# A change to a kernel

A Trainium2 kernel in raw Bass. Each change is traced through the code before it is run; then its result is given, and at the end why.

## The inputs

From the reference program:

~~~python
D_MODEL = 2048
BATCH = 1
SEQ = 256
DEPTH = 1
RMS_EPS = 1e-6
ROPE_THETA = 10000.0
MIX_WIDTH = D_MODEL
HG_WIDTH = MIX_WIDTH // 2
HG_DK = 128
HG_DV = 128
HG_HEADS = HG_WIDTH // HG_DV
HG_CHUNK = 64
NSA_WIDTH = MIX_WIDTH - HG_WIDTH
NSA_DH = 64
NSA_HEADS = NSA_WIDTH // NSA_DH
NSA_KV = 2
NSA_REP = NSA_HEADS // NSA_KV
CMP_LEN = 32
CMP_STRIDE = 16
CMP_HIDDEN = 256
SEL_LEN = 64
SEL_TOP = 16
WINDOW = 512
Q_BLOCK = 128
MEM_LEN = 256
X_HEADS = 4
X_DH = 128
D_FF = ((8 * D_MODEL // 3) + 255) // 256 * 256
IN_SIZES = (HG_HEADS * HG_DK, HG_HEADS * HG_DK, HG_WIDTH, HG_WIDTH,
            NSA_WIDTH,
            NSA_KV * NSA_DH, NSA_KV * NSA_DH,
            NSA_KV * NSA_DH, NSA_KV * NSA_DH,
            NSA_KV * NSA_DH, NSA_KV * NSA_DH,
            NSA_HEADS * 3)
D_IN = sum(IN_SIZES)
kernel_name = "hybrid_hgrn2_nsa_macaron_layer"
~~~

The reference program's inputs, by name, type and shape:

~~~text
x: float32 [1, 256, 2048]
mem: float32 [1, 256, 2048]
positions: int32 [1, 256]
ffn1_norm: float32 [1, 2048]
ffn1_w_gate: float32 [1, 2048, 5632]
ffn1_w_up: float32 [1, 2048, 5632]
ffn1_w_down: float32 [1, 5632, 2048]
mix_norm: float32 [1, 2048]
w_in: float32 [1, 2048, 5936]
hgrn_lb_logits: float32 [2, 1024]
hgrn_out_norm: float32 [1, 1024]
nsa_cmp_pe: float32 [1, 32, 64]
nsa_cmp_k_w1: float32 [1, 2048, 256]
nsa_cmp_k_w2: float32 [1, 256, 64]
nsa_cmp_v_w1: float32 [1, 2048, 256]
nsa_cmp_v_w2: float32 [1, 256, 64]
w_out: float32 [1, 2048, 2048]
xattn_norm: float32 [1, 2048]
mem_norm: float32 [1, 2048]
xattn_wq: float32 [1, 2048, 512]
xattn_wk: float32 [1, 2048, 512]
xattn_wv: float32 [1, 2048, 512]
xattn_wo: float32 [1, 512, 2048]
ffn2_norm: float32 [1, 2048]
ffn2_w_gate: float32 [1, 2048, 5632]
ffn2_w_up: float32 [1, 2048, 5632]
ffn2_w_down: float32 [1, 5632, 2048]
final_norm: float32 [2048]
~~~

## The kernel

This version passes the check below. Parts that the changes do not touch are left out, as marked.

~~~python
from contextlib import ExitStack
import concourse.bass as bass
from concourse import mybir
P = 128
F32 = mybir.dt.float32
F32R = mybir.dt.float32r
I32 = mybir.dt.int32
U8 = mybir.dt.uint8
ALU = mybir.AluOpType
ACT = mybir.ActivationFunctionType
AX_X = mybir.AxisListType.X
D = 2048
SEQ = 256
NT = SEQ // P
MEM = 256
EPS = 1e-6
D_FF = 5632
HG_HEADS, HG_D = 8, 128
HG_W = HG_HEADS * HG_D
NSA_HEADS, NSA_KV, DH = 16, 2, 64
REP = NSA_HEADS // NSA_KV
CMP_LEN, CMP_STRIDE, CMP_HIDDEN = 32, 16, 256
N_CMP = (SEQ - CMP_LEN) // CMP_STRIDE + 1
CPAD = 16
X_HEADS, X_DH = 4, 128
D_IN = 4 * HG_W + NSA_HEADS * DH + 6 * NSA_KV * DH + NSA_HEADS * 3
C_NSA = 4 * HG_W
C_KV = NSA_HEADS * DH
C_GATE = C_KV + 6 * NSA_KV * DH
W_NSA = C_GATE + NSA_HEADS * 3
NEG = -1e30
TWO_PI = 6.283185307179586
PI_A = 6.28125
PI_B = 0.00193500518798828125
PI_C = TWO_PI - PI_A - PI_B
ROUND = 12582912.0
NW = 512
KT_U = 2
SLOTS = 4
KD = D // P
KF = D_FF // P
U_G = KD // KT_U
U_D = KF // KT_U
FF_CHUNKS = D_FF // NW
D_CHUNKS = D // NW
IN_GROUPS = ([(C_NSA + C_KV, NW), (C_NSA + C_KV + NW, D_IN - C_NSA - C_KV - NW),
              (C_NSA, NW), (C_NSA + NW, NW)]
             + [(c, NW) for c in (1024, 1536, 0, 512, 2048, 2560, 3072, 3584)])
U_MEMK = 0
U_MEMV = U_MEMK + U_G
U_GU1 = U_MEMV + U_G
U_DN1 = U_GU1 + 2 * U_G * FF_CHUNKS
U_IN = U_DN1 + U_D * D_CHUNKS
CMP = -1
MID = ([(g, j) for g in range(5) for j in range(U_G)] + [(5, j) for j in range(6)]
       + [(CMP, j) for j in range(U_G)] + [(5, j) for j in range(6, U_G)]
       + [(g, j) for g in range(6, len(IN_GROUPS)) for j in range(U_G)])
OUT_ORDER = (6, 7, 4, 5, 0, 1, 2, 3)
U_CMP = U_IN + MID.index((CMP, 0))
U_OUT = U_IN + len(MID)
FILL_ROPE, FILL_ROPED, FILL_Q, FILL_K, FILL_CMP = 1, 2, 2, 2, U_G
FILL_HID, FILL_KV, FILL_SC, FILL_PC = 2, 2, 2, 4
_LEFT = (len(MID) - 4 * U_G - 8 * FILL_ROPE - FILL_ROPED - FILL_Q - FILL_K - FILL_CMP - FILL_HID - FILL_KV - FILL_SC
         - FILL_PC)
SLOTS_U, SLOTS_ALL = 22, 36
ITEM_UNITS = [_LEFT * (i + 1) // SLOTS_U - _LEFT * i // SLOTS_U for i in range(SLOTS_U)]
HG_STEPS = 3 + 2 * 7
assert U_IN + 4 * U_G + 8 * FILL_ROPE + FILL_ROPED + FILL_Q + FILL_K == U_CMP
U_XQ = U_OUT + U_G * D_CHUNKS
U_XO = U_XQ + U_G
U_XOG = X_HEADS // KT_U
U_GU2 = U_XO + U_XOG * D_CHUNKS
U_DN2 = U_GU2 + 2 * U_G * FF_CHUNKS
U_END = U_DN2 + U_D * D_CHUNKS
B_MEM = 0
B_X = B_MEM + 4
B_KX = B_X + 4
B_H1 = B_KX + 1
B_MIXN = B_H1 + FF_CHUNKS
B_MIX = B_MIXN + 4
B_XAN = B_MIX + 4
B_F2N = B_XAN + 4
B_H2 = B_F2N + 4
V_F1, V_MIX, V_XA, V_MEM, V_F2, V_LB, V_PE, V_HG = 0, 16, 32, 48, 64, 80, 96, 112
V_ROWS = 120
N_MEM, N_F1, N_MIX, N_XA, N_F2, N_FIN = range(6)
LEVELS = [1, 2, 4, 8, 16, 32, 64]
def layer_program(nc, a, c, out):
    with ExitStack() as ctx:
        def sem(name):
            return ctx.enter_context(nc.semaphore(name))
        arena = ctx.enter_context(nc.sbuf_tensor("arena", [P, 206 * 1024], U8))
        base = (nc.sbuf_base - 206 * 1024 + 63) // 64 * 64
        at = [base]
        def put(name, shape, dt, size=4):
            n = size
            for s in shape[1:]:
                n *= s
            t = nc.alloc_sbuf_tensor_at(name, shape, dt, offset=at[0])
            at[0] += (n + 31) // 32 * 32
            return t
        x = put("x", [P, NT, D], F32)
        at_xT = [at[0]]
        xT_hi = put("xT_hi", [P, KD, SEQ], F32R)
        xT_lo = put("xT_lo", [P, KD, SEQ], F32R)
        xt_end = at[0]
        w_raw = put("w_raw", [P, SLOTS, KT_U, NW], F32)
        w_hi = put("w_hi", [P, SLOTS, KT_U, NW], F32R)
        w_lo = put("w_lo", [P, SLOTS, KT_U, NW], F32R)
        sg = put("silu_gate", [P, NT, NW], F32)
        hb = put("ff_hidden", [P, NT, NW], F32)
        keep = at[0]
        kxT = put("kxT", [P, X_HEADS, MEM], F32)
        vx = put("vx", [P, MEM // P, X_HEADS * X_DH], F32)
        fnorm = nc.alloc_sbuf_tensor_at("final_norm_rows", [P, D], F32, offset=keep)
        ident = put("ident", [P, P], F32)
        causal = put("causal", [P, SEQ], F32)
        cmp_add = put("cmp_add", [P, NT, N_CMP], F32)
        cmp_mul = put("cmp_mul", [P, NT, N_CMP], F32)
        diag_blk = put("diag_blk", [P, REP], F32)
        inv_f = put("inv_f", [P, DH // 2], F32)
        pos_i = put("pos_i", [P, NT], I32)
        pos_f = put("pos_f", [P, NT], F32)
        vec = put("vec", [P, V_ROWS], F32)
        sin_t = put("sin_t", [P, NT, DH // 2], F32)
        cos_t = put("cos_t", [P, NT, DH // 2], F32)
        ss = put("ss", [P, 6, NT, 4], F32)
        var = put("var", [P, 6, NT], F32)
        std = put("std", [P, 6, NT], F32)
        rstd = put("rstd", [P, 6, NT], F32)
        lb_w = put("lb_w", [P, 5, HG_HEADS], F32)
        w2 = put("w2", [P, 2, 2, DH], F32)
        ff = at[0]
        ffT_hi = put("ffT_hi", [P, KF, SEQ], F32R)
        ffT_lo = put("ffT_lo", [P, KF, SEQ], F32R)
        ff_end = at[0]
        assert ff_end <= base + 206 * 1024, ff_end - base
        def place(name, shape, off, dt=F32):
            n = 1 if dt == U8 else 4
            for s in shape[1:]:
                n *= s
            assert ff + off + n <= ff_end, name
            return nc.alloc_sbuf_tensor_at(name, shape, dt, offset=ff + off)
        mem_x = place("mem_x", [P, NT, D], 0)
        vec_rows = place("vec_rows", [P, P], 16384)
        ang = place("ang", [P, 4, NT, DH // 2], 16896)
        z_qf = place("z_qf", [P, NT, 2 * HG_W], 0)
        z_ig = place("z_ig", [P, NT, 2 * HG_W], 16384)
        z_n = place("z_n", [P, NT, W_NSA], 32768)
        o1 = 32768 + 4 * NT * W_NSA
        qT = place("qT", [P, REP, SEQ], o1)
        kT = place("kT", [P, 2, NSA_KV, SEQ], o1 + 8192)
        rtmp = place("rtmp", [P, 4, NSA_HEADS * DH // 2], o1 + 12288)
        blk = place("blk", [P, KD, 66], o1 + 12288)
        blk_hi = place("blk_hi", [P, KD, 66], o1 + 16640, F32R)
        blk_lo = place("blk_lo", [P, KD, 66], o1 + 20992, F32R)
        o2 = o1 + 25344
        hid = place("hid", [P, CMP_HIDDEN], o2)
        hidT = place("hidT", [P, 2, 64], o2 + 1024)
        hid_rep = place("hid_rep", [P, 2, NSA_KV, REP * N_CMP], o2 + 1536)
        kcT = place("kcT", [P, 32], o2 + 3456)
        v_blk = place("v_blk", [P, NSA_KV, REP * DH], o2 + 3584)
        gate = place("gate", [P, NT, NSA_HEADS, 3], o2 + 7680)
        mx = place("mx", [P, NT, NSA_HEADS, 2], o2 + 8064)
        sm = place("sm", [P, NT, NSA_HEADS, 2], o2 + 8320)
        rc = place("rc", [P, NT, NSA_HEADS, 2], o2 + 8576)
        cstat = place("cstat", [P, NT, 2, NSA_HEADS], o2 + 8832)
        pc = place("pc", [P, NT, NSA_HEADS * N_CMP], o2 + 9088)
        pcT = place("pcT", [P, NT, NSA_KV, P], o2 + 11008)
        prob = [place("prob0", [P, 2, 512], o1 + 12288), place("prob1", [P, 2, 512], o1 + 16640),
                sg]
        probT = place("probT", [P, 2, 512], o1 + 20992)
        xt = at_xT
        def place_xt(name, shape):
            n = 4
            for d in shape[1:]:
                n *= d
            t_ = nc.alloc_sbuf_tensor_at(name, shape, F32, offset=xt[0])
            xt[0] += n
            assert xt[0] <= xt_end, name
            return t_
        fT = place_xt("fT", [P, HG_HEADS, SEQ])
        qfT = place_xt("qfT", [P, HG_HEADS, SEQ])
        kgT = place_xt("kgT", [P, HG_HEADS, SEQ])
        tots = {1: fT}
        for m in LEVELS[1:]:
            tots[m] = place_xt(f"tot{m}", [P, HG_HEADS, SEQ // m])
        hst = place("hst", [P, 4, NT, HG_HEADS], 88576)
        att = place("att", [P, HG_HEADS, NT, P], 0)
        att_x = place("att_x", [P, HG_HEADS, P], 8192)
        lvl_f32 = place("lvl_f32", [P, len(LEVELS), P // 2], 86016)
        lvl_mask = place("lvl_mask", [P, len(LEVELS), P // 2], 88064, U8)
        qx = place("qx", [P, NT, X_HEADS * X_DH], 16384)
        qxT = place("qxT", [P, X_HEADS, SEQ], 20480)
        px = place("px", [P, X_HEADS, NT, MEM], 67584)
        pxT = place("pxT", [P, X_HEADS, MEM // P, SEQ], 24576)
        xst = place("xst", [P, 3, X_HEADS, NT], 67584 + 8192)
        MIX_HI, MIX_LO, OX = 0, 6, 40
        MEM_T = 28
        psum = ctx.enter_context(nc.psum_tensor("psum", [P, 8, 512], F32))
        pair = [psum[:, 0:2, :], psum[:, 2:4, :]]
        turn = [psum[:, 4:6, :].rearrange("p b (k t) -> p (b k) t", t=SEQ),
                psum[:, 6:8, :].rearrange("p b (k t) -> p (b k) t", t=SEQ)]
        hturn = [psum[:, 2 * b:2 * b + 2, :].rearrange("p b (k t) -> p (b k) t", t=SEQ) for b in range(2)]
        w_loaded = [sem(f"w_loaded{i}") for i in range(SLOTS)]
        w_hi_ready = sem("w_hi_ready")
        w_lo_ready = sem("w_lo_ready")
        unit_done = sem("unit_done")
        turned = sem("turned")
        turn_hi = sem("turn_hi")
        turn_lo = sem("turn_lo")
        const_loaded = sem("const_loaded")
        vec_loaded = sem("vec_loaded")
        mask_loaded = sem("mask_loaded")
        mem_loaded = [sem(f"mem_loaded{i}") for i in range(4)]
        x_loaded = [sem(f"x_loaded{i}") for i in range(4)]
        vec_turned = sem("vec_turned")
        vec_ready = sem("vec_ready")
        sq_done = sem("sq_done")
        var_ready = sem("var_ready")
        std_ready = sem("std_ready")
        rstd_ready = sem("rstd_ready")
        trig_args = sem("trig_args")
        trig_ready = sem("trig_ready")
        lb_exp = sem("lb_exp")
        kv_taken = sem("kv_taken")
        gate_ready = sem("gate_ready")
        h_ready = sem("h_ready")
        x_ready = sem("x_ready")
        z_ready = sem("z_ready")
        dve_step = sem("dve_step")
        act_step = sem("act_step")
        roped = sem("roped")
        q_turned = sem("q_turned")
        q_taken = sem("q_taken")
        k_turned = sem("k_turned")
        k_taken = sem("k_taken")
        tok_turned = sem("tok_turned")
        blk_ready = sem("blk_ready")
        blk_hi_ready = sem("blk_hi_ready")
        blk_lo_ready = sem("blk_lo_ready")
        hid_ready = sem("hid_ready")
        hid_turned = sem("hid_turned")
        hidT_ready = sem("hidT_ready")
        kvc_done = sem("kvc_done")
        kvc_ready = sem("kvc_ready")
        sc_done = sem("sc_done")
        sc_ready = sem("sc_ready")
        ec_ready = sem("ec_ready")
        pc_ready = sem("pc_ready")
        pc_turned = sem("pc_turned")
        pcT_ready = sem("pcT_ready")
        gates_ready = sem("gates_ready")
        s_done = sem("s_done")
        s_taken = sem("s_taken")
        e_ready = sem("e_ready")
        p_ready = sem("p_ready")
        p_turned = sem("p_turned")
        pT_ready = sem("pT_ready")
        pv_done = sem("pv_done")
        o_taken = sem("o_taken")
        f_turned = sem("f_turned")
        f_sig = sem("f_sig")
        hq_turned = sem("hq_turned")
        hq_taken = sem("hq_taken")
        kf_ready = sem("kf_ready")
        dg_done = sem("dg_done")
        dg_taken = sem("dg_taken")
        qk_ready = sem("qk_ready")
        lv_done = sem("lv_done")
        lv_taken = sem("lv_taken")
        cross_done = sem("cross_done")
        cross_taken = sem("cross_taken")
        ho_done = sem("ho_done")
        ho_sq = sem("ho_sq")
        ho_gated = sem("ho_gated")
        ho_var = sem("ho_var")
        ho_std = sem("ho_std")
        g_silu = sem("g_silu")
        mix_ready = sem("mix_ready")
        qx_ready = sem("qx_ready")
        qx_turned = sem("qx_turned")
        qx_taken = sem("qx_taken")
        xs_done = sem("xs_done")
        xm_ready = sem("xm_ready")
        xe_ready = sem("xe_ready")
        xp_ready = sem("xp_ready")
        xp_turned = sem("xp_turned")
        xpT_ready = sem("xpT_ready")
        xo_done = sem("xo_done")
        xo_hi = sem("xo_hi")
        xo_lo = sem("xo_lo")
        fn_loaded = sem("fn_loaded")
        fn_applied = sem("fn_applied")
        out_scaled = sem("out_scaled")
        out_ready = sem("out_ready")
        stored = sem("stored")
        block = ctx.enter_context(nc.Block())
        def cols(w, j, c0, width):
            return w[KT_U * P * j:KT_U * P * (j + 1), c0:c0 + width].rearrange("(k p) n -> p k n", p=P)
        def dyn_cols(w, j, chunk):
            return w[KT_U * P * j:KT_U * P * (j + 1), bass.ts(chunk, NW)].rearrange("(k p) n -> p k n", p=P)
        @block.sync
        def _(sp):
            def load(u, slot, src, first=False):
                if not first:
                    sp.wait_ge(w_lo_ready, u - (SLOTS - 1))
                sp.dma_start(w_raw[:, slot, :, 0:src.shape[2]], src).then_inc(w_loaded[slot], 16)
            for g, w in enumerate((a["wk"], a["wv"])):
                for j in range(U_G):
                    u = U_MEMK + U_G * g + j
                    load(u, u % SLOTS, cols(w, j, 0, NW), first=u < SLOTS)
            def gate_up(u0, wg, wu):
                with sp.Fori(0, FF_CHUNKS) as ch:
                    for k, w in enumerate((wg, wu)):
                        for j in range(U_G):
                            kk = U_G * k + j
                            load(u0 + 2 * U_G * ch + kk, (u0 + kk) % SLOTS, dyn_cols(w, j, ch))
            def down(u0, w):
                for n in range(D_CHUNKS):
                    for j in range(U_D):
                        u = u0 + U_D * n + j
                        load(u, u % SLOTS, cols(w, j, n * NW, NW))
            gate_up(U_GU1, a["g1"], a["u1"])
            down(U_DN1, a["d1"])
            for i, (g, j) in enumerate(MID):
                if i == 2 * U_G:
                    sp.wait_ge(z_ready, 1)
                    sp.dma_start(lvl_f32[:], c["lvl_mask"]).then_inc(mask_loaded, 16)
                src = cols(a["cw1"], j, 0, NW) if g == CMP else cols(a["w_in"], j, *IN_GROUPS[g])
                load(U_IN + i, (U_IN + i) % SLOTS, src)
            for n in range(D_CHUNKS):
                for j in range(U_G):
                    u = U_OUT + U_G * n + j
                    load(u, u % SLOTS, cols(a["w_out"], OUT_ORDER[j], n * NW, NW))
            for j in range(U_G):
                load(U_XQ + j, (U_XQ + j) % SLOTS, cols(a["wq"], j, 0, NW))
            for n in range(D_CHUNKS):
                for j in range(U_XOG):
                    u = U_XO + U_XOG * n + j
                    load(u, u % SLOTS, cols(a["wo"], j, n * NW, NW))
            gate_up(U_GU2, a["g2"], a["u2"])
            sp.wait_ge(xo_lo, 1)
# ... lines 344 to 348 left out
            sp.wait_ge(out_scaled, 1)
            sp.dma_start(out[P:SEQ, 0:D - NW], x[:, 1, 0:D - NW]).then_inc(stored, 16)
            for t in range(NT):
                sp.wait_ge(out_ready, t + 2)
# ... lines 353 to 355 left out
        def _(act):
            chain = [0]
            def link(ins):
                chain[0] += 1
                ins.then_inc(act_step, 1)
                act.wait_ge(act_step, chain[0])
            def split(u, slot, turn_no, first=False):
                act.wait_ge(w_loaded[slot], 16 * turn_no)
                if not first:
                    act.wait_ge(unit_done, u - (SLOTS - 1))
                nc.scalar.activation(w_hi[:, slot], w_raw[:, slot], ACT.Copy).then_inc(w_hi_ready, 1)
            def step(u):
                if u + SLOTS < U_END:
                    split(u + SLOTS, u % SLOTS, u // SLOTS + 2)
            mid = [0]
            def fill(n):
                for _ in range(n):
                    step(U_IN + mid[0])
                    mid[0] += 1
            def take(b, pos, dst, kt, scale=None, junk=None):
                act.wait_ge(turned, b + 1)
                if scale is None:
                    nc.scalar.activation(dst[:, kt:kt + 4, :] if isinstance(kt, int) else dst[:, bass.ts(kt[0], 4), :],
                                         turn[pos], ACT.Copy).then_inc(turn_hi, 1)
                    return
                for j in range(4):
                    last = nc.scalar.activation(dst[:, kt + j, :], turn[pos][:, j, :], ACT.Copy,
                                                scale=vec[:, scale + j:scale + j + 1])
                last.then_inc(turn_hi, 1)
            def squares(src, norm, n):
                for t in range(NT):
                    last = nc.scalar.activation(sg[:, t, :], src[:, t, n * NW:(n + 1) * NW], ACT.Square,
                                                accum_out=ss[:, norm, t, n:n + 1])
                last.then_inc(sq_done, 1)
                sq[0] += 1
                act.wait_ge(sq_done, sq[0])
            sq = [0]
            def root(norm):
                act.wait_ge(var_ready, norm + 1)
                nc.scalar.activation(std[:, norm, :], var[:, norm, :], ACT.Sqrt).then_inc(std_ready, 1)
            def load_mem(n):
                act.dma_start(mem_x[:, :, n * NW:(n + 1) * NW],
                              a["mem"][:, n * NW:(n + 1) * NW].rearrange("(t p) n -> p t n", p=P))\
                   .then_inc(mem_loaded[n], 16)
# ... lines 400 to 417 left out
            for n in range(4):
                act.wait_ge(mem_loaded[n], 16)
                squares(mem_x, N_MEM, n)
                if n == 0:
                    act.wait_ge(vec_ready, 1)
                take(B_MEM + n, n % 2, ffT_hi, MEM_T + 4 * n, V_MEM + 4 * n)
                split(n, n, 1, first=True)
            root(N_MEM)
# ... lines 426 to 443 left out
            def ffn_up(u0, norm, b_h, b_x3, s_x3, base_c):
                def body(ch, first):
                    for k in range(2 * U_G):
                        u = u0 + 2 * U_G * ch + k
                        split(u + SLOTS, (u0 + k) % SLOTS, (u0 + k) // SLOTS + 2 + (2 * U_G // SLOTS) * ch)
                        if k == 4:
                            if not first:
                                take(b_h - 1 + ch, 0, ffT_hi, (ch - 1,))
                            elif b_x3 is not None:
                                squares_take3()
# ... lines 454 to 464 left out
                def squares_take3():
                    take(b_x3, 0, xT_hi, 12, s_x3 + 12)
                    root(norm)
                    act.wait_ge(rstd_ready, norm + 1)
# ... lines 469 to 473 left out
            def ffn_down(u0, norm, b_h, b_x, s_x, xr):
                for n in range(D_CHUNKS):
                    for k in range(U_D):
                        step(u0 + U_D * n + k)
                        if k == 4:
                            if n == 0:
                                take(b_h + FF_CHUNKS - 1, 0, ffT_hi, KF - 4)
                            elif b_x is not None:
                                take(b_x + n - 1, 0, xT_hi, 4 * (n - 1), s_x + 4 * (n - 1))
                    act.wait_ge(x_ready, xr + n + 1)
                    squares(x, norm, n)
# ... lines 485 to 520 left out
            def width(i):
                return P if i < 8 else 2 * P
            def exps(i):
                t, h0 = i // 8, 2 * (i % 8)
                act.wait_ge(s_taken, i + 1)
                for hh in range(2):
                    for b in range(2):
                        w = width(i)
                        r = prob[i % 3][:, hh, b * w:(b + 1) * w]
                        last = nc.scalar.activation(r, r, ACT.Exp, scale=DH ** -0.5,
                                                    bias=mx[:, t, h0 + hh, b:b + 1],
                                                    accum_out=sm[:, t, h0 + hh, b:b + 1])
                last.then_inc(e_ready, 1)
            def takeT(m):
                act.wait_ge(p_turned, m + 1)
                if m >= 2:
                    act.wait_ge(pv_done, m - 1)
                w = 2 * width(m // 2)
                nc.scalar.activation(probT[:, m % 2, 0:w], psum[:, 6, 0:w], ACT.Copy).then_inc(pT_ready, 1)
# ... lines 540 to 556 left out
            def slot(q):
                if q < SLOTS_U:
                    fill(ITEM_UNITS[q])
                elif hg_at[0] < HG_STEPS:
                    recurrence_step()
# ... lines 562 to 573 left out
            nc.scalar.activation(att_x[:].rearrange("p h s -> p (h s)"),
                                 psum[:, 0:2, :].rearrange("p b n -> p (b n)"), ACT.Copy).then_inc(cross_taken, 1)
            take(B_MIX, 0, ffT_hi, MIX_HI + 12)
            for t in range(NT):
                act.wait_ge(ho_done, t + 1)
# ... lines 579 to 582 left out
            nc.scalar.activation(hst[:, 2], hst[:, 1], ACT.Sqrt).then_inc(ho_std, 1)
            take(B_MIX + 1, 1, ffT_hi, MIX_HI + 8)
            for n in range(D_CHUNKS):
                for j in range(U_G):
                    step(U_OUT + U_G * n + j)
                    if j == 2 and n == 0:
                        for m in range(2):
                            take(B_MIX + 2 + m, m, ffT_hi, MIX_HI + 4 * m, V_HG + 4 * m)
                    if j == 4 and n:
                        take(B_XAN + n - 1, 0, xT_hi, 4 * (n - 1), V_XA + 4 * (n - 1))
# ... lines 593 to 612 left out
            act.wait_ge(xo_done, 1)
            nc.scalar.activation(ffT_hi[:, OX:OX + 4, :], turn[0], ACT.Copy).then_inc(xo_hi, 1)
            for n in range(D_CHUNKS):
                for j in range(U_XOG):
# ... lines 617 to 629 left out
        def _(dve):
            chain = [0]
            def link(ins):
                chain[0] += 1
                ins.then_inc(dve_step, 1)
                dve.wait_ge(dve_step, chain[0])
            def split(u, slot):
                dve.wait_ge(w_hi_ready, u + 1)
                nc.vector.tensor_tensor(w_lo[:, slot], w_raw[:, slot], w_hi[:, slot].bitcast(F32), ALU.subtract)\
                  .then_inc(w_lo_ready, 1)
            def step(u):
                if u + SLOTS < U_END:
                    split(u + SLOTS, u % SLOTS)
            mid = [0]
            def fill(n):
# ... lines 645 to 671 left out
            def variance(norm, sq):
                dve.wait_ge(sq_done, sq)
                link(nc.vector.tensor_reduce(var[:, norm, :], ss[:, norm], AX_X, ALU.add))
                nc.vector.tensor_scalar(var[:, norm, :], var[:, norm, :], 1.0 / D, EPS, ALU.mult, ALU.add)\
                  .then_inc(var_ready, 1)
            def inverse(norm):
                dve.wait_ge(std_ready, norm + 1)
                nc.vector.reciprocal(rstd[:, norm, :], std[:, norm, :]).then_inc(rstd_ready, 1)
                dve.wait_ge(rstd_ready, norm + 1)
            dve.wait_ge(vec_turned, 1)
            nc.vector.tensor_copy(vec[:], psum[:, 7, 0:V_ROWS]).then_inc(vec_ready, 1)
            for n in range(4):
                take(B_MEM + n, n % 2, ffT_lo, MEM_T + 4 * n, ffT_hi, MEM_T + 4 * n, V_MEM + 4 * n)
                split(n, n)
            variance(N_MEM, 4)
# ... lines 687 to 731 left out
            def ffn_up(u0, norm, b_h, b_x3, s_x3, base_c, sq):
                def body(ch, first):
                    for k in range(2 * U_G):
                        u = u0 + 2 * U_G * ch + k
                        split(u + SLOTS, (u0 + k) % SLOTS)
                        if k == 4:
                            if not first:
                                take(b_h - 1 + ch, 0, ffT_lo, (ch - 1,), ffT_hi, (ch - 1,))
                            elif b_x3 is not None:
                                take(b_x3, 0, xT_lo, 12, xT_hi, 12, s_x3 + 12)
# ... lines 742 to 754 left out
            def residual(src, n, factor):
                for t in range(NT):
                    xc = x[:, t, n * NW:(n + 1) * NW]
                    last = nc.vector.scalar_tensor_tensor(out=xc, in0=src[:, t, :], scalar=factor, in1=xc,
                                                          op0=ALU.mult, op1=ALU.add)
                last.then_inc(x_ready, 1)
            def ffn_down(u0, b_h, b_x, s_x):
                for n in range(D_CHUNKS):
                    for k in range(U_D):
                        step(u0 + U_D * n + k)
                        if k == 4:
                            if n == 0:
                                take(b_h + FF_CHUNKS - 1, 0, ffT_lo, KF - 4, ffT_hi, KF - 4)
                            elif b_x is not None:
                                take(b_x + n - 1, 0, xT_lo, 4 * (n - 1), xT_hi, 4 * (n - 1), s_x + 4 * (n - 1))
# ... lines 770 to 863 left out
            def maxima(i):
# ... lines 865 to 869 left out
                for hh in range(2):
                    for b in range(2):
                        last = nc.vector.tensor_tensor_reduce(
                            out=prob[i % 3][:, hh, b * w:(b + 1) * w], in0=psum[:, 4 + hh, b * w:(b + 1) * w],
                            in1=causal[:, SEQ - w:SEQ], scale=1.0, scalar=-3e38, op0=ALU.add, op1=ALU.max,
                            accum_out=mx[:, t, h0 + hh, b:b + 1])
                link(last)
# ... lines 877 to 891 left out
            def take_o(k):
                t, g = k // 2, k % 2
                dve.wait_ge(pv_done, REP * (k + 1))
                nc.vector.tensor_copy(z_n[:, t, g * 512:(g + 1) * 512], psum[:, 7, :]).then_inc(o_taken, 1)
            hg_at = [0]
            def recurrence_step():
# ... lines 898 to 930 left out
                t4 = tots[m][:, hs].rearrange("p h (b x) -> p (h b) x", x=2)
                nb = HG_HEADS // 2 * SEQ // (2 * m)
                if m < LEVELS[-1]:
                    nc.vector.tensor_tensor(tots[2 * m][:, hs].rearrange("p h b -> p (h b)"),
# ... lines 935 to 947 left out
            def slot(q):
                if q < SLOTS_U:
                    fill(ITEM_UNITS[q])
                elif hg_at[0] < HG_STEPS:
                    recurrence_step()
# ... lines 953 to 962 left out
            while hg_at[0] < HG_STEPS:
                recurrence_step()
            take(B_MIX, 0, ffT_lo, MIX_LO + 12, ffT_hi, MIX_HI + 12)
            dve.wait_ge(g_silu, 1)
            for t in range(NT):
# ... lines 968 to 974 left out
            nc.vector.tensor_scalar(hst[:, 1], hst[:, 0], 1.0 / HG_D, EPS, ALU.mult, ALU.add).then_inc(ho_var, 1)
            take(B_MIX + 1, 1, ffT_lo, MIX_LO + 8, ffT_hi, MIX_HI + 8)
            dve.wait_ge(ho_std, 1)
            link(nc.vector.reciprocal(hst[:, 3], hst[:, 2]))
# ... lines 979 to 984 left out
            for n in range(D_CHUNKS):
                for j in range(U_G):
                    step(U_OUT + U_G * n + j)
                    if j == 2 and n == 0:
                        for m in range(2):
                            take(B_MIX + 2 + m, m, ffT_lo, MIX_LO + 4 * m, ffT_hi, MIX_HI + 4 * m, V_HG + 4 * m)
                    if j == 4 and n:
                        take(B_XAN + n - 1, 0, xT_lo, 4 * (n - 1), xT_hi, 4 * (n - 1), V_XA + 4 * (n - 1))
# ... lines 993 to 1016 left out
            dve.wait_ge(xo_hi, 1)
            nc.vector.tensor_tensor(ffT_lo[:, OX:OX + 4, :], turn[0], ffT_hi[:, OX:OX + 4, :].bitcast(F32),
                                    ALU.subtract).then_inc(xo_lo, 1)
            for n in range(D_CHUNKS):
# ... lines 1021 to 1036 left out
        def _(pe):
            def unit(u, slot, hi, khi, lo, klo, dst, width, first, last):
                pe.wait_ge(w_lo_ready, u + 1)
                for kk in range(KT_U):
                    for t in range(NT):
                        ts = slice(t * P, (t + 1) * P)
                        passes = ((hi[:, khi + kk, ts], w_hi), (hi[:, khi + kk, ts], w_lo), (lo[:, klo + kk, ts], w_hi))
                        for n, (act_t, w) in enumerate(passes):
                            mm = nc.tensor.matmul(dst[:, t, 0:width], act_t, w[:, slot, kk, 0:width],
                                                  start=(first and kk == 0 and n == 0),
                                                  stop=(last and kk == KT_U - 1 and n == 2))
                mm.then_inc(unit_done, 1)
            def batch(b, pos, src, wait_taken=True):
                if wait_taken:
                    pe.wait_ge(turn_lo, b)
                for j in range(4):
                    for t in range(NT):
                        tr = nc.tensor.transpose(turn[pos][:, j, t * P:(t + 1) * P], src(j, t), ident[:])
                tr.then_inc(turned, 1)
            def x_tiles(n):
                return lambda j, t: x[:, t, (4 * n + j) * P:(4 * n + j + 1) * P]
# ... lines 1058 to 1067 left out
            for g, u0 in enumerate((U_MEMK, U_MEMV)):
                for j in range(U_G):
                    if g == 0 and j % 2 == 0:
                        pe.wait_ge(turn_lo, B_MEM + j // 2 + 1)
                    unit(u0 + j, (u0 + j) % SLOTS, ffT_hi, MEM_T + 2 * j, ffT_lo, MEM_T + 2 * j, pair[g], NW,
                         j == 0, j == U_G - 1)
                    if g == 0 and j % 2 == 0:
# ... lines 1075 to 1081 left out
            def ffn_up(u0, b_x, b_h, b_x3, free_a, free_b, base_c):
                def body(ch, first):
                    for k in range(2 * U_G):
# ... lines 1085 to 1089 left out
                        if k == U_G:
                            pe.wait_ge(*free_b) if first else pe.wait_ge(h_ready, base_c + ch)
                        unit(u0 + 2 * U_G * ch + k, (u0 + k) % SLOTS, xT_hi, 2 * j, xT_lo, 2 * j, pair[g], NW,
                             j == 0, j == U_G - 1)
                        if k == 3:
# ... lines 1095 to 1103 left out
            def ffn_down(u0, b_h, b_x, base_c, xr):
                for n in range(D_CHUNKS):
                    for k in range(U_D):
# ... lines 1107 to 1114 left out
                        u = u0 + U_D * n + k
                        unit(u, u % SLOTS, ffT_hi, 2 * k, ffT_lo, 2 * k, pair[n % 2], NW, k == 0, k == U_D - 1)
                        if k == 3:
                            if n == 0:
# ... lines 1119 to 1126 left out
            def fill(n):
                for _ in range(n):
# ... lines 1129 to 1131 left out
                    if g == CMP:
                        if j == 0:
                            pe.wait_ge(z_ready, 5)
                        pe.wait_ge(w_lo_ready, u + 1)
                        for kk in range(KT_U):
                            for n_, (tok, w) in enumerate(((blk_hi, w_hi), (blk_hi, w_lo), (blk_lo, w_hi))):
                                mm = nc.tensor.matmul(psum[0:66, 0, :], tok[:, 2 * j + kk, :], w[:, u % SLOTS, kk, :],
                                                      start=(j == 0 and kk == 0 and n_ == 0),
                                                      stop=(j == U_G - 1 and kk == KT_U - 1 and n_ == 2))
                        mm.then_inc(unit_done, 1)
                        continue
# ... lines 1143 to 1149 left out
                    if g == 0 and j % 2 == 0:
                        pe.wait_ge(turn_lo, B_MIXN + j // 2 + 1)
                    unit(u, u % SLOTS, xT_hi, 2 * j, xT_lo, 2 * j, pair[g % 2], IN_GROUPS[g][1],
                         j == 0, j == U_G - 1)
            fill(4)
# ... lines 1155 to 1222 left out
            def scores(i):
                t, h0 = i // 8, 2 * (i % 8)
                w = P if t == 0 else 2 * P
                if i:
                    pe.wait_ge(s_taken, i)
                for hh in range(2):
                    h = h0 + hh
                    r = slice((h % 2) * DH, (h % 2 + 1) * DH)
                    for b in range(2):
                        mm = nc.tensor.matmul(psum[:, 4 + hh, b * w:(b + 1) * w], qT[r, h // 2, t * P:(t + 1) * P],
                                              kT[r, b, h // REP, 0:w], start=True, stop=True)
                mm.then_inc(s_done, 1)
            def turn_p(m):
                i, hh = m // 2, m % 2
                w = P if i < 8 else 2 * P
                pe.wait_ge(p_ready, i + 1)
                if m == 0:
                    pe.wait_ge(pcT_ready, 1)
                else:
                    pe.wait_ge(pT_ready, m)
                for k in range(2 * w // P):
                    tr = nc.tensor.transpose(psum[:, 6, k * P:(k + 1) * P], prob[i % 3][:, hh, k * P:(k + 1) * P], ident[:])
                tr.then_inc(p_turned, 1)
# ... lines 1246 to 1308 left out
            def slot(q):
                if q < SLOTS_U:
                    fill(ITEM_UNITS[q])
                elif hg_at[0] < HG_STEPS:
                    recurrence_step()
# ... lines 1314 to 1330 left out
            for h in range(HG_HEADS):
                mm = nc.tensor.matmul(psum[:, h // 4, (h % 4) * P:(h % 4 + 1) * P], kgT[:, h, 0:P],
                                      qfT[:, h, P:SEQ], start=True, stop=True)
            mm.then_inc(cross_done, 1)
            pe.wait_ge(o_taken, 4)
# ... lines 1336 to 1347 left out
            for n in range(D_CHUNKS):
                if n >= 2:
                    pe.wait_ge(x_ready, 4 + n - 1)
                for j in range(U_G):
                    if n == 0 and j % 2 == 0:
                        pe.wait_ge(turn_lo, B_MIX + j // 2 + 1)
                    u = U_OUT + U_G * n + j
                    unit(u, u % SLOTS, ffT_hi, MIX_HI + 2 * OUT_ORDER[j], ffT_lo, MIX_LO + 2 * OUT_ORDER[j],
                         pair[n % 2], NW, j == 0, j == U_G - 1)
                    if j == 2 and n == 0:
# ... lines 1358 to 1366 left out
            for j in range(U_G):
                if j % 2 == 0:
                    pe.wait_ge(turn_lo, B_XAN + j // 2 + 1)
                u = U_XQ + j
                unit(u, u % SLOTS, xT_hi, 2 * j, xT_lo, 2 * j, pair[0], NW, j == 0, j == U_G - 1)
                if j == 3:
                    pe.wait_ge(x_ready, 8)
# ... lines 1374 to 1385 left out
            for h in range(X_HEADS):
                pe.wait_ge(xp_ready, h + 1)
                for k in range(MEM // P):
                    for t in range(NT):
                        tr = nc.tensor.transpose(psum[:, 4 + h, k * SEQ + t * P:k * SEQ + (t + 1) * P],
                                                 px[:, h, t, k * P:(k + 1) * P], ident[:])
                tr.then_inc(xp_turned, 1)
# ... lines 1393 to 1402 left out
            for n in range(D_CHUNKS):
# ... lines 1404 to 1409 left out
                for j in range(U_XOG):
                    u = U_XO + U_XOG * n + j
                    unit(u, u % SLOTS, ffT_hi, OX + 2 * j, ffT_lo, OX + 2 * j, pair[(n + 1) % 2], NW,
                         j == 0, j == U_XOG - 1)
                if n:
# ... lines 1415 to 1418 left out
def constants():
# ... lines 1420 to 1422 left out
    valid = end[None, None, :] <= (tok[:, None, None] + P * np.arange(NT)[None, :, None])
    key = np.arange(SEQ)
    causal = np.where(key[None, :] <= tok[:, None] + P, 0.0, NEG)
    masks = np.zeros((P, len(LEVELS), P // 2), np.float32)
# ... lines 1427 to 1442 left out
def kernel(**inputs):
# ... lines 1444 to 1461 left out
    for name, value in laid.items():
        arrays["in_" + name] = np.ascontiguousarray(value)
        given[name] = nc.dram_tensor("in_" + name, arrays["in_" + name].shape,
                                     mybir.dt.from_np(arrays["in_" + name].dtype), kind="ExternalInput").ap()
    for name, value in constants().items():
        arrays["c_" + name] = value
        tables[name] = nc.dram_tensor("c_" + name, value.shape, mybir.dt.from_np(value.dtype),
                                      kind="ExternalInput").ap()
    out = nc.dram_tensor("out", (SEQ, D), F32, kind="ExternalOutput").ap()
    layer_program(nc, given, tables, out)
    r = run_bass_kernel_spmd(nc, [arrays], core_ids=[0])
    return r.results[0]["out"].reshape(1, SEQ, D)
~~~

## The check

Each version is built for the chip and then run in the instruction-level simulator with its race detector on. The run must end, and the outputs must be finite and agree with the reference within bounds. A version can fail by a data race, a semaphore race, a deadlock, NaN or inf, wrong values, a read of memory that it has not written, or a refusal by the build. The simulator fills memory that was never written with NaN and refuses most reads of bytes that still belong to an earlier tile.

## Change 1, to the kernel above

~~~diff
--- before.py
+++ after.py
@@ -37,6 +37,7 @@
 NW = 512
 KT_U = 2
 SLOTS = 4
+PAD = 4
 KD = D // P
 KF = D_FF // P
 U_G = KD // KT_U
@@ -105,8 +106,8 @@
         xT_lo = put("xT_lo", [P, KD, SEQ], F32R)
         xt_end = at[0]
         w_raw = put("w_raw", [P, SLOTS, KT_U, NW], F32)
-        w_hi = put("w_hi", [P, SLOTS, KT_U, NW], F32R)
-        w_lo = put("w_lo", [P, SLOTS, KT_U, NW], F32R)
+        w_hi, w_lo = (put(n, [P, SLOTS, KT_U * NW + PAD], F32R)[:, :, 0:KT_U * NW].rearrange("p s (k n) -> p s k n", k=KT_U)
+                      for n in ("w_hi", "w_lo"))
         sg = put("silu_gate", [P, NT, NW], F32)
         hb = put("ff_hidden", [P, NT, NW], F32)
         keep = at[0]
@@ -131,14 +132,15 @@
         lb_w = put("lb_w", [P, 5, HG_HEADS], F32)
         w2 = put("w2", [P, 2, 2, DH], F32)
         ff = at[0]
-        ffT_hi = put("ffT_hi", [P, KF, SEQ], F32R)
-        ffT_lo = put("ffT_lo", [P, KF, SEQ], F32R)
+        ffT_hi, ffT_lo = (put(n, [P, KF, SEQ + PAD], F32R)[:, :, 0:SEQ] for n in ("ffT_hi", "ffT_lo"))
         ff_end = at[0]
         assert ff_end <= base + 206 * 1024, ff_end - base
         def place(name, shape, off, dt=F32):
             n = 1 if dt == U8 else 4
             for s in shape[1:]:
                 n *= s
+            if off >= 16384:
+                off += KF * 4 * PAD
             assert ff + off + n <= ff_end, name
             return nc.alloc_sbuf_tensor_at(name, shape, dt, offset=ff + off)
         mem_x = place("mem_x", [P, NT, D], 0)
~~~

### Trace

1. The hunks in order.
   - `PAD = 4` is a new global.
   - `w_hi`, `w_lo` are allocated as [P, 4, 1028] F32R, cut to 1024 and viewed as `p s k n`.
   - `ffT_hi`, `ffT_lo` are allocated as [P, 44, 260] and cut to 256.
   - `place` adds `KF * 4 * PAD` = 704 bytes to every offset of 16384 or more. No semaphore, PSUM bank or loop changes.

2. Space, in bytes. `x`, `xT_hi`, `xT_lo` take 49152, and `w_raw` brings it to 65536. Each of `w_hi`, `w_lo` takes 16448, reaching 98432. `sg`, `hb` reach 106624, and `kxT`, `vx` 114816. The small tables add 512+1024+128+128+32+128+32+32+480+256+256+192+64+64+64+160+1024 = 4576, so `ff` = 119392. Each ffT takes 44·260·4 = 45760, a multiple of 32, so `ff_end` = 210912. The limit is 210944. The assert holds with 32 bytes left.

3. Are the new views legal? `w_hi[:, slot]` has k stride 512 and n stride 1, contiguous over 1024 elements, with slots 4112 bytes apart. `w[:, slot, kk, 0:width]` has unit step. `ffT_hi[:, kt:kt+4, :]` is [P, 4, 256] with row step 260, against `turn[pos]` of [P, 4, 256], so the shapes agree. Addresses are multiples of 4, as the Trainium skill's operand alignment rule asks, and partitions still come from dim 0. The names now hold sliced views; printed uses index them and then call `.bitcast(F32)`. The dynamic `bass.ts(kt[0], 4)` steps 4·260 elements through the view.

4. Does anything read pad bytes? Matmuls read `ffT_hi[:, khi + kk, ts]` with ts ending at 256, and weights end at 512 per k. The four pad columns lie outside every view.

5. Overlays below 16384 keep byte offsets while ffT rows grow from 1024 to 1040. `MIX_HI` tiles 0 to 15 now end at 16624 in data. `z_qf` ends at 16384 and `z_ig` starts at 16384+704 = 17088. Does the store of tile 15 hit `z_ig`, which may still hold gate input? 16624 < 17088 closes it.

6. Tiles against `att` (0 to 8192) and `att_x` (8192 to 12288). `take(B_MIX, ...)` writes tiles 12 to 15 from 12480, clear of `att_x`. Tiles 8 to 11 span 8320 to 12464, inside the former `att_x` conflict, and are taken after `ho_done` waits for both t. Tile 7 now reaches 8304, into `att_x`. It is taken at `B_MIX + 2 + m`, later than the take that already covers `att_x`, so no live reader remains.

7. `MIX_LO` tiles 6 to 21 start at 45760+6240 = 52000 and end at 68624. `z_n` ends at 33472+14720 = 48192, below them. `qT` is 48192 to 56384, `kT` to 60480, `prob0` 60480 to 64576, `prob1` 64832 to 68928, `probT` from 69184.
   - MIX_LO+12 (64480 to 68624) meets `prob0` and `prob1`, as before (63488 to 67584 against ends 63872 and 68224).
   - MIX_LO+8 (60320 to 64464) meets `kT` and `prob0`, as before.
   - MIX_LO+4 (56160 to 60304) meets `qT` and `kT`, as before; MIX_LO+0 meets `qT`.
   - Among these buffers no batch gains a new partner, and `probT` stays clear.

8. A new overlap: `px` starts at 67584+704 = 68288, while tile 21 of `ffT_lo` runs 67600 to 68624. Formerly they touched only at 67584. Can `px` be written while an output projection matmul still reads tile 21? `px` holds cross-attention scores, which need `U_XQ`. Those units follow all `U_OUT` units on PE, and the Trainium skill states matmuls start and complete in program order. The `px` writer needs score matmuls later still, so the reads are over. The exact lines of that writer are left out; the waits behind that data dependency carry the order.

9. Other cross-attention buffers: `qx` 17088 to 21184, `qxT` to 25280, `pxT` to 33472, `px` to 76480, then `xst`. `ffT_hi[:, OX:OX + 4]` is 41600 to 45760 and its low part 87360 to 91520. All are disjoint.

10. Early phase: `mem_x` 0 to 16384, `vec_rows` from 17088, `ang` to 18624. MEM_T tiles start at 29120 and 74880. Clear.

11. Top end: `pcT` ends at 86592, `lvl_f32` is 86720 to 88512, `lvl_mask` 88768 to 89216, `hst` 89280 to 89536, below 91520. The mask load waits for `z_ready` 1, which follows the first down projection's reads of low tiles 39 to 41.

12. Weighing: no fault was found. The riskiest new access is `px` over low tile 21, closed by PE order from `U_OUT` through `U_XQ` to the scores. Left-out users of the views and the 32-byte margin carry the remaining risk. The forecast is a pass.

Verdict before the run: it passes the check (chance of passing: 88 in 100).

### Result

The version passed the check. It also gave the right result on a Trainium2 chip.

## Why change 1 passed

A near version failed with a data race:

~~~text
RaceCondition: Single-core race (core 0)
WRITE(ffT_hi_77) without proper synchronization with prior op READ(z_ig_83) which is PE instruction #5284, but this WRITE is only synchronized with PE instructions through #5283.
Prior Instruction I-8776 :  PE Matmult wait:S[cross_taken]>=1 out=[dt.float32@psum_set:[[4096, 128], [1, 128]]] in=[dt.float32@z_ig_83_set:[[4096, 128], [1, 128]], dt.float32@att_116_set:[[2048, 128], [1, 128]]] start_tensor_calc=True stop_tensor_calc=True tile_size=(128, 128) tile_position=(0, 0) 
[cut]
~~~

From that version to this one:

~~~diff
--- before.py
+++ after.py
@@ -140,4 +140,6 @@
             for s in shape[1:]:
                 n *= s
+            if off >= 16384:
+                off += KF * 4 * PAD
             assert ff + off + n <= ff_end, name
             return nc.alloc_sbuf_tensor_at(name, shape, dt, offset=ff + off)
~~~

The deciding place is the border between `ffT_hi` and the overlay `z_ig`. In the kernel before the change a row was 1024 bytes, so tiles 0 to 15 ended at 16384, exactly where `z_ig` began. With `SEQ + PAD` a row is 1040 bytes and tile 15 holds data up to 15·1040 + 1024 = 16624. The added `if off >= 16384:` / `off += KF * 4 * PAD` moves `z_ig` to 17088, leaving 464 bytes between them.

The near version lacks those two lines. There tile 15 covers the first 240 bytes of `z_ig`. The message names a WRITE to `ffT_hi` against a PE Matmult that reads `z_ig` and `att` and waits for `cross_taken` >= 1. The writer is likely `take(B_MIX, 0, ffT_hi, MIX_HI + 12)`, which fills tiles 12 to 15 on the queue that has just raised `cross_taken`. It waits for `turned`, and the message says the write is synchronized with PE only through #5283, while the reader is #5284.

The deciding rule comes from the code's byte offsets and the message: a write to bytes that a matmul still reads needs a wait covering that matmul. Here the bytes are disjoint, so none is needed. Whether the near version goes wrong on a chip is not run.

The trace in hindsight. The forecast was right. Step 5 decided it: 16624 against 17088, the border between `ffT_hi` and `z_ig`, the two buffers that the near version's message names. Step 9 has two false end offsets: in "41600 to 45760", tile 43 ends its data at 43·1040 + 1024 = 45744, and the low part at 91504, not 91520. Disjointness stands. Step 6 is loose where it puts tiles 8 to 11, 8320 to 12464, "inside the former `att_x` conflict": `att_x` ends at 12288, so they run 176 bytes past it, into bytes that tile 12 covered before. Its conclusion stands. The space total, 210912 of 210944, recounts correctly. Step 8 rested on the left-out writer of `px`, and step 11 on left-out lines that raise `z_ready`. The pass settles for the checker the doubts about those two overlaps, the new views and the 32-byte margin; the separate chip run gave the right result.

To carry over. When rows of a buffer that shares raw byte offsets with overlays are padded, recompute the end of each written tile range and compare it with every overlay's start. Borders that met exactly before, such as 16384 here, come first, together with the reader that the writer's waits do not cover.
